# A change to a kernel

A Trainium2 kernel in Tile. Each change is traced through the code before it is run; then its result is given, and at the end why.

## The inputs

From the reference program:

~~~python
D_MODEL = 1024
BATCH = 1
SEQ = 512
DEPTH = 1
DEC_BATCH = 1
DEC_SEQ = 64
PAST_LEN = 512
CHUNK = 64
D_A = D_MODEL
D_B = D_MODEL
CONV_A_WIDTH = 3
CONV_B_WIDTH = 31
D_FF = 2816
D_IN = 3 * D_A + 2 * D_B + 2 * D_MODEL
EPS = 1e-6
kernel_name = "hybrid_streaming_conv_encoder_step"
_drawn_inputs = setup_inputs
def setup_inputs(seed: int = 0) -> dict:
    key = jax.random.key(seed)
    k = jax.random.split(key, 24)
    f32 = jnp.float32
    def nrm(kk, shape, scale):
        return jax.random.normal(kk, shape, f32) * scale
    def gain(kk, shape):
        return 1.0 + 0.02 * jax.random.normal(kk, shape, f32)
    L = DEPTH
    return {
        "x_prompt": nrm(k[0], (BATCH, SEQ, D_MODEL), 1.0),
        "x_sample": nrm(k[1], (DEC_BATCH, DEC_SEQ, D_MODEL), 1.0),
        "cache_conv_a": nrm(k[2], (L, DEC_BATCH, CONV_A_WIDTH - 1, D_A), 1.0),
        "cache_conv_b": nrm(k[3], (L, DEC_BATCH, CONV_B_WIDTH - 1, D_B), 1.0),
        "ffn1_norm": gain(k[4], (L, D_MODEL)),
        "ffn1_w_gate_up": nrm(k[5], (L, D_MODEL, 2 * D_FF), D_MODEL ** -0.5),
        "ffn1_w_down": nrm(k[6], (L, D_FF, D_MODEL), D_FF ** -0.5),
        "mix_norm": gain(k[7], (L, D_MODEL)),
        "w_in": nrm(k[8], (L, D_MODEL, D_IN), D_MODEL ** -0.5),
        "conv_a_w": nrm(k[9], (L, CONV_A_WIDTH, D_A), CONV_A_WIDTH ** -0.5),
        "conv_b_w": nrm(k[10], (L, CONV_B_WIDTH, D_B), CONV_B_WIDTH ** -0.5),
        "conv_b_bias": nrm(k[11], (L, D_B), 0.02),
        "conv_b_ln_g": gain(k[12], (L, D_B)),
        "conv_b_ln_b": nrm(k[13], (L, D_B), 0.02),
        "w_a_out": nrm(k[14], (L, D_A, D_MODEL), D_A ** -0.5),
        "w_b_out": nrm(k[15], (L, D_B, D_MODEL), D_B ** -0.5),
        "w_out": nrm(k[16], (L, D_MODEL, D_MODEL), D_MODEL ** -0.5),
        "ffn2_norm": gain(k[17], (L, D_MODEL)),
        "ffn2_w_gate_up": nrm(k[18], (L, D_MODEL, 2 * D_FF), D_MODEL ** -0.5),
        "ffn2_w_down": nrm(k[19], (L, D_FF, D_MODEL), D_FF ** -0.5),
        "final_norm": gain(k[20], (D_MODEL,)),
    }
def setup_inputs(seed=0):
    import zlib
    import numpy as np
    out = dict(_drawn_inputs(seed))
    spreads = {}
    factors = {'ffn1_norm': 4.79,
     'conv_b_bias': 5.01,
     'conv_b_ln_g': 46.387,
     'conv_b_ln_b': 45.075,
     'ffn2_norm': 8.0,
     'final_norm': 8.704,
     'cache_conv_a': 5.662}
    for name, (base, spread) in spreads.items():
        noise = np.random.default_rng([zlib.crc32(name.encode()), seed]).standard_normal(out[name].shape)
        drawn = base * np.exp(spread * noise) if base else spread * noise
        out[name] = __import__('jax').numpy.asarray(drawn.astype(out[name].dtype))
    for name, factor in factors.items():
        out[name] = (out[name] * factor).astype(out[name].dtype)
    return out
~~~

## The kernel

This version passes the check below.

~~~python
from contextlib import ExitStack
import concourse.bass as bass
import concourse.tile as tile
from concourse import mybir
from concourse._compat import with_exitstack
F32 = mybir.dt.float32
F32R = mybir.dt.float32r
I32 = mybir.dt.int32
AF = mybir.ActivationFunctionType
ALU = mybir.AluOpType
P = 128
D = 1024
KT = D // P
DFF = 2816
FT = DFF // P
SEQ = 512
DSEQ = 64
T = SEQ + DSEQ
H = T // 2
EPS = 1e-6
WA, WB = 3, 31
HA, HB = WA - 1, WB - 1
LA = HA + SEQ + HA + DSEQ
LB = HB + SEQ + HB + DSEQ
R_N1, R_NM, R_N2, R_NF = 0, 1, 2, 3
R_CA = 4
R_CB = R_CA + WA
R_BIAS = R_CB + WB
R_LG, R_LB = R_BIAS + 1, R_BIAS + 2
R_HA = R_LB + 1
R_HB = R_HA + HA
NPAR = R_HB + HB
NHIST = 2 * HB + 2 * HA
GROUPS = (range(0, FT // 2), range(FT // 2, FT))
LATE = range(5, KT)
HALVES = ((0, H), (H, T))
LATE_SPANS = (((0, 320),), ((320, T),))
FIRST_KS = (1, 3, 4)
WARM = 10
RS = 0.703952253
LN_AT = 4
POOL_TAPS = (4,) + 6 * (13,) + (9,)
class Ordered:
    def __init__(self, tc, engine):
        self.tc, self.engine = tc, engine
    def __getattr__(self, op):
        fn = getattr(self.engine, op)
        def call(*args, **kwargs):
            return self.tc.keep_in_program_order(fn(*args, **kwargs))
        return call
@with_exitstack
def tile_encoder_step(
    ctx: ExitStack,
    tc: tile.TileContext,
    x, params, ffn1_gu, ffn1_dn, w_in, w_a_out, w_b_out, w_out, ffn2_gu, ffn2_dn,
    y, hist,
):
    nc = tc.nc
    pe, dve, sca, pool = (
        Ordered(tc, e) for e in (nc.tensor, nc.vector, nc.scalar, nc.gpsimd)
    )
    cpool = ctx.enter_context(tc.tile_pool(name="cpool", bufs=1))
    wraw = ctx.enter_context(tc.tile_pool(name="wraw", bufs=3))
    wsp = ctx.enter_context(tc.tile_pool(name="wsp", bufs=3))
    act = ctx.enter_context(tc.tile_pool(name="act", bufs=38))
    conv = ctx.enter_context(tc.tile_pool(name="conv", bufs=KT))
    tmp = ctx.enter_context(tc.tile_pool(name="tmp", bufs=4))
    rpool = ctx.enter_context(tc.tile_pool(name="rpool", bufs=1))
    mmps = ctx.enter_context(tc.tile_pool(name="mmps", bufs=4, space=bass.MemoryType.PSUM))
    uid = [0]
    def nm(s):
        uid[0] += 1
        return f"{s}_{uid[0]}"
    def atile(dt=F32, n=T):
        return act.tile([P, 640], dt, tag="act", name=nm("act"))[:, :n]
    def wtile(tag, dt=F32, n=LB):
        return conv.tile([P, LB], dt, tag=tag, name=nm(tag), bufs=2)[:, :n]
    def ctile():
        return conv.tile([P, T], F32, tag="c", name=nm("c"))
    def ttile(dt=F32):
        return tmp.tile([P, T], dt, tag="tmp", name=nm("tmp"))
    def psum2():
        return mmps.tile([P, 2, 512], F32, tag="mm", name=nm("mm"))
    def halves(ap):
        return ap.rearrange("p (s n) -> p s n", s=2)
    def half(ap, s):
        return ap[:, s * H : (s + 1) * H]
    ones = cpool.tile([P, P], F32, tag="ones", name="ones")
    pool.memset(ones, 1.0)
    ones_r = cpool.tile([P, P], F32R, tag="ones_r", name="ones_r")
    eps = cpool.tile([P, 1], F32, tag="eps", name="eps")
    pool.memset(eps, EPS)
    prm_src = params.rearrange("p (r j) -> p r j", j=KT)
    gains = cpool.tile([P, R_CA, KT], F32, tag="gains", name="gains")
    sca.dma_start(gains, prm_src[:, :R_CA, :])
    prm = cpool.tile([P, NPAR - R_CA, KT], F32, tag="prm", name="prm")
    hst = cpool.tile([P, KT, NHIST], F32, tag="hst", name="hst")
    X = [cpool.tile([P, T], F32, tag=f"x{j}", name=f"x{j}") for j in range(KT)]
    def table(func):
        t = cpool.tile([P, 1], F32, tag="table", name=nm("table"))
        sca.activation(t, eps, func)
    sca.copy(ones_r, ones)
    warm = psum2()
    for _ in range(WARM):
        pe.matmul(warm[:, 0, :P], ones, ones, start=True, stop=True)
    def par(j, r, n=1):
        return gains[:, r : r + n, j] if r < R_CA else prm[:, r - R_CA : r - R_CA + n, j]
    class Stream:
        def __init__(self, ahead):
            self.src, self.ready, self.ahead, self.done = [], {}, ahead, 0
        def add(self, w, row0, k, col0, kept=False):
            ap = w[0, row0 : row0 + k * P, col0 : col0 + P].rearrange("(k p) n -> p k n", p=P)
            self.src.append((ap, k, kept))
            return len(self.src) - 1
        def prep(self, low=dve):
            n = self.done
            self.done += 1
            ap, k, kept = self.src[n]
            raw = wraw.tile([P, KT, P], F32, tag="raw", name=nm("raw"))[:, :k, :]
            nc.sync.dma_start(raw, ap)
            if kept:
                hi, lo = (
                    (atile(F32R, k * P) if kept is True else wtile(kept, F32R, k * P)).rearrange(
                        "p (k n) -> p k n", n=P
                    )
                    for _ in range(2)
                )
            else:
                hi, lo = (
                    wsp.tile([P, KT, P], F32R, tag=t, name=nm(t))[:, :k, :] for t in ("whi", "wlo")
                )
            sca.copy(hi, raw)
            low.tensor_tensor(lo, raw, hi.bitcast(F32), op=ALU.subtract)
            self.ready[n] = (hi, lo)
        def get(self, n):
            while self.done < min(len(self.src), n + 1 + self.ahead):
                self.prep()
            return self.ready.pop(n)
    ws = Stream(2)
    plan = {}
    def plan_tile(name, w, row0, ks, col0, kept=False):
        plan[name] = []
        for i, k in enumerate(ks):
            at = kept[i] if isinstance(kept, tuple) else kept
            plan[name].append(ws.add(w, row0, k, col0, kept=at))
            row0 += k * P
    FIRST = [("f1", "g", 0), ("f1", "u", 0), ("f1", "g", 1)]
    def gu_col(part, i):
        return i * P + (DFF if part == "u" else 0)
    def plan_ffn(f, gu, dn):
        for g, grp in enumerate(GROUPS):
            for i in grp:
                for part in "gu":
                    if (f, part, i) not in plan:
                        plan_tile((f, part, i), gu, 0, (KT,), gu_col(part, i))
            for j in range(KT):
                if f == "f2" and g == 1 and j in LATE:
                    ks, kept = (4, 4, 3), True if j < KT - 1 else ("w", "wp", "pt")
                else:
                    ks, kept = (6, 5), False
                plan_tile((f, "d", g, j), dn, grp[0] * P, ks, j * P, kept=kept)
    for name in FIRST:
        plan[name] = []
    row = 0
    for k in FIRST_KS:
        for name in FIRST:
            plan[name].append(ws.add(ffn1_gu, row, k, gu_col(*name[1:]), kept=True))
        row += k * P
    plan_ffn("f1", ffn1_gu, ffn1_dn)
    for j in range(KT):
        for b in (4, 3):
            plan_tile(("p", b, j), w_in, 0, (KT,), b * D + j * P)
    for j in range(KT):
        for b in (1, 2, 0):
            plan_tile(("p", b, j), w_in, 0, (KT,), b * D + j * P)
    for j in range(KT):
        plan_tile(("p", 5, j), w_in, 0, (KT,), 5 * D + j * P)
        plan_tile(("ya", j), w_a_out, 0, (KT,), j * P)
    for j in range(KT):
        plan_tile(("p", 6, j), w_in, 0, (KT,), 6 * D + j * P)
    for j in range(KT):
        plan_tile(("yb", j), w_b_out, 0, (KT,), j * P)
    for j in range(KT):
        plan_tile(("o", j), w_out, 0, (KT,), j * P)
    plan_ffn("f2", ffn2_gu, ffn2_dn)
    def mm(ps, w, kk, xs, first, last, spans=HALVES):
        (whi, wlo), (xh, xl) = w, xs
        for n, (a, b) in enumerate(((whi, xh), (whi, xl), (wlo, xh))):
            for s, (i, e) in enumerate(spans):
                pe.matmul(
                    ps[:, s, : e - i], a[:, kk, :], b[:, i:e],
                    start=first and n == 0, stop=last and n == 2,
                )
    def chunks(name):
        got = []
        for n in plan[name]:
            w = ws.get(n)
            got += [(w, kk) for kk in range(ws.src[n][1])]
        return got
    pool_taps, dve_taps = [], []
    portion = [0, 0, 0]
    def fill(n_dve, n_pool=0):
        for _ in range(min(n_pool, len(pool_taps))):
            if dve_taps and pool_taps[0][0] > dve_taps[0][0] + 1:
                break
            pool_taps.pop(0)[1]()
        for _ in range(min(n_dve, len(dve_taps))):
            if pool_taps and pool_taps[0][0] <= dve_taps[0][0]:
                break
            dve_taps.pop(0)[1]()
    early = {}
    def product(name, xs):
        if name in early:
            return early.pop(name)[:, :, :H]
        ps = psum2()
        fill(portion[0])
        k = 0
        for n in plan[name]:
            w = ws.get(n)
            for kk in range(ws.src[n][1]):
                mm(ps, w, kk, xs[k], k == 0, k == len(xs) - 1)
                k += 1
        fill(*portion[1:])
        return ps[:, :, :H]
    def high(v):
        hi = atile(F32R)
        sca.copy(hi, v)
        return hi
    def low(v, hi):
        lo = atile(F32R)
        dve.tensor_tensor(lo, v, hi.bitcast(F32), op=ALU.subtract)
        return lo
    def split(v):
        hi = high(v)
        return hi, low(v, hi)
    def split_scaled(v, g):
        hi, lo = atile(F32R), atile(F32R)
        sca.activation(hi, v, AF.Copy, scale=g)
        dve.scalar_tensor_tensor(lo, v, g, hi.bitcast(F32), op0=ALU.mult, op1=ALU.subtract)
        return hi, lo
    class Sum:
        def __init__(self):
            self.acc = rpool.tile([P, T], F32, tag="acc", name=nm("acc"), bufs=2)
            self.n, self.last, self.pending, self.terms = 0, None, [], None
        def square(self, v, by=sca, span=slice(0, T)):
            self.n += 1
            out = (self.acc if self.n == 1 else ttile())[:, span]
            if by is sca:
                by.activation(out, v[:, span], AF.Square)
            else:
                by.tensor_tensor(out, v[:, span], v[:, span], op=ALU.mult)
            if self.n == KT:
                self.last = out
            elif self.n > 1:
                self.pending.append((out, span))
        def add(self, e):
            if self.pending:
                v, span = self.pending.pop(0)
                e.tensor_tensor(self.acc[:, span], self.acc[:, span], v, op=ALU.add)
        def plain(self, v):
            self.n += 1
            if self.n == 1:
                pool.tensor_copy(self.acc, v)
            elif self.n < KT:
                pool.tensor_tensor(self.acc, self.acc, v, op=ALU.add)
            else:
                self.last = v
        def gather(self, span=slice(0, T)):
            acc, hi, lo = (v[:, span] for v in (self.acc, ttile(F32R), ttile(F32R)))
            dve.tensor_tensor(acc, acc, self.last, op=ALU.add)
            sca.copy(hi, acc)
            dve.tensor_tensor(lo, acc, hi.bitcast(F32), op=ALU.subtract)
            self.terms = [(ones_r, hi), (ones_r, lo)]
        def total(self, spans=HALVES):
            p = psum2()
            span = slice(spans[0][0], spans[-1][1])
            terms = self.terms or [(ones, self.acc[:, span]), (ones, self.last)]
            for s, (i, e) in enumerate(spans):
                for n, (one, v) in enumerate(terms):
                    pe.matmul(
                        p[:, s, : e - i], one, v[:, i - span.start : e - span.start],
                        start=n == 0, stop=n == 1,
                    )
            n = spans[0][1] - spans[0][0]
            return p[:, :, :n] if len(spans) == 2 else p[:, 0, :n]
    def rstd(total, spans=HALVES):
        a, t = ttile(), ttile()
        r = rpool.tile([P, T], F32, tag="r", name=nm("r"), bufs=2)
        tot = total.total(spans)
        span = slice(spans[0][0], spans[-1][1])
        dve.tensor_scalar(
            halves(a) if len(spans) == 2 else a[:, span], tot, 1.0 / D, EPS,
            op0=ALU.mult, op1=ALU.add,
        )
        each = [(r[:, i:e], a[:, i:e], t[:, i:e]) for i, e in spans]
        steps = (
            lambda y, a, t: dve.tensor_scalar(
                y.bitcast(I32), a.bitcast(I32), -0.5, 1595932665.0, op0=ALU.mult, op1=ALU.add
            ),
            lambda y, a, t: dve.scalar_tensor_tensor(
                t, y, -RS, y, op0=ALU.mult, op1=ALU.mult
            ),
            lambda y, a, t: dve.tensor_tensor(t, t, a, op=ALU.mult),
            lambda y, a, t: dve.scalar_tensor_tensor(
                y, t, 2.38924456 * RS, y, op0=ALU.add, op1=ALU.mult
            ),
            lambda y, a, t: dve.tensor_tensor(t, y, y, op=ALU.mult),
            lambda y, a, t: dve.tensor_tensor(a, t, a, op=ALU.mult),
            lambda y, a, t: dve.tensor_scalar(t, a, 0.375, -1.25, op0=ALU.mult, op1=ALU.add),
            lambda y, a, t: dve.tensor_tensor(t, t, a, op=ALU.mult),
            lambda y, a, t: dve.scalar_tensor_tensor(y, t, 1.875, y, op0=ALU.add, op1=ALU.mult),
        )
        for step in steps:
            for y, x, v in each:
                step(y, x, v)
        return r
    ss = Sum()
    xg = []
    def load(j):
        nc.sync.dma_start(X[j], x[j * P : (j + 1) * P, :])
    def begin(j):
        xg.append(split_scaled(X[j], par(j, R_N1)))
    def weights(lo=dve):
        for _ in FIRST:
            ws.prep(lo)
    def squares(*js):
        for j in js:
            ss.square(X[j], pool if j in (0, 2, 4) else sca)
    load(0)
    begin(0)
    squares(0)
    weights()
    load(1)
    begin(1)
    weights()
    load(2)
    load(3)
    begin(2)
    begin(3)
    squares(1, 2)
    weights(pool)
    for j in range(4, KT):
        load(j)
    ss.add(dve)
    ss.add(dve)
    squares(3)
    begin(4)
    begin(5)
    ss.add(dve)
    squares(5, 4)
    ss.add(dve)
    ss.add(dve)
    begin(6)
    begin(7)
    squares(6, 7)
    ss.add(dve)
    for _ in range(3):
        ws.prep(pool)
    nc.sync.dma_start(prm, prm_src[:, R_CA:, :])
    table(AF.Silu)
    first = {name: psum2() for name in FIRST}
    firstw = {}
    for name in FIRST:
        firstw[name] = []
        for n in plan[name]:
            w = ws.ready.pop(n)
            firstw[name] += [(w, kk) for kk in range(ws.src[n][1])]
    for k in range(KT):
        if k == KT - 1:
            R1 = rstd(ss)
        for name in FIRST:
            w, kk = firstw[name][k]
            mm(first[name], w, kk, xg[k], k == 0, k == KT - 1)
    early.update(first)
    def update(j, ps):
        dve.scalar_tensor_tensor(halves(X[j]), ps, 0.5, halves(X[j]), op0=ALU.mult, op1=ALU.add)
    def ffn(f, xg, sums, finish, R=None):
        for g, grp in enumerate(GROUPS):
            hs = []
            for i in grp:
                t = ttile()
                ps = product((f, "g", i), xg)
                if R is None:
                    R = rstd(sums)
                dve.tensor_tensor(halves(t), ps, halves(R), op=ALU.mult)
                sca.activation(t, t, AF.Silu)
                pool.tensor_tensor(t, t, R, op=ALU.mult)
                ps = product((f, "u", i), xg)
                dve.tensor_tensor(halves(t), ps, halves(t), op=ALU.mult)
                hs.append(split(t))
            if g == 0:
                for j in range(KT):
                    update(j, product((f, "d", g, j), hs))
            else:
                finish(hs)
    def finish1(hs):
        for j in range(KT):
            update(j, product(("f1", "d", 1, j), hs))
            nxg.append(split_scaled(X[j], par(j, R_NM)))
            nss.square(X[j])
            nss.add(pool)
    nss, nxg = Sum(), []
    ffn("f1", xg, ss, finish1, R1)
    ss, xg = nss, nxg
    ss.gather()
    def gated(name, xs, t, dst, h):
        ps = product(name, xs)
        for d0, s, n0, n in ((h, 0, 0, H), (h + H, 1, 0, SEQ - H), (2 * h + SEQ, 1, SEQ - H, DSEQ)):
            dve.tensor_tensor(
                dst[:, d0 : d0 + n], ps[:, s, n0 : n0 + n], t[:, s * H + n0 : s * H + n0 + n],
                op=ALU.mult,
            )
    def history(dst, h, j, r_h, col):
        pool.memset(dst[:, :h], 0.0)
        pool.tensor_copy(dst[:, h + SEQ : 2 * h + SEQ], par(j, r_h, h))
    def keep_history(src, h, length, j, col):
        pool.tensor_copy(hst[:, j, col : col + h], src[:, SEQ : SEQ + h])
        pool.tensor_copy(hst[:, j, col + h : col + 2 * h], src[:, length - h : length])
    lnsum = Sum()
    R = None
    C = []
    def taps_of(j, G):
        N = LB - HB
        w, n_pool = [], POOL_TAPS[j]
        def tap(k):
            gk, t = G[:, k : k + N], par(j, R_CB + k)
            n = k - n_pool
            if k == 0:
                w.append(wtile("wp", n=N))
                sca.activation(w[0], gk, AF.Identity, scale=t, bias=par(j, R_BIAS))
            elif n < 0:
                v = wtile("pt", n=N)
                sca.activation(v, gk, AF.Copy, scale=t)
                pool.tensor_tensor(w[0], w[0], v, op=ALU.add)
            elif n < 2:
                w.append(wtile("w", n=N))
                if n == 0:
                    dve.scalar_tensor_tensor(w[1], gk, t, w[0], op0=ALU.mult, op1=ALU.add)
                else:
                    dve.tensor_scalar(w[2], gk, t, None, op0=ALU.mult)
            else:
                v = w[1 + n % 2]
                dve.scalar_tensor_tensor(v, gk, t, v, op0=ALU.mult, op1=ALU.add)
        def total():
            c = ctile()
            for o, i, n in ((0, 0, SEQ), (SEQ, HB + SEQ, DSEQ)):
                dve.tensor_tensor(
                    c[:, o : o + n], w[1][:, i : i + n], w[2][:, i : i + n], op=ALU.add
                )
            lnsum.plain(c)
            C.append(c)
        for k in range(WB):
            (pool_taps if k < n_pool else dve_taps).append((j, lambda k=k: tap(k)))
        dve_taps.append((j, total))
    portion[:] = 1, 3, 3
    for j in range(KT):
        t = ttile()
        ps = product(("p", 4, j), xg)
        if R is None:
            R = rstd(ss)
        dve.tensor_tensor(halves(t), ps, halves(R), op=ALU.mult)
        sca.activation(t, t, AF.Sigmoid)
        pool.tensor_tensor(t, t, R, op=ALU.mult)
        G = atile(F32, LB)
        history(G, HB, j, R_HB, 0)
        gated(("p", 3, j), xg, t, G, HB)
        keep_history(G, HB, LB, j, 0)
        taps_of(j, G)
    R2 = rpool.tile([P, T], F32, tag="r2", name="r2")
    pool.tensor_tensor(R2, R, R, op=ALU.mult)
    AB = []
    for j in range(KT):
        portion[:] = 1, 2, 3
        t = ttile()
        ps = product(("p", 1, j), xg)
        dve.tensor_tensor(halves(t), ps, halves(R2), op=ALU.mult)
        G = atile(F32, LA)
        history(G, HA, j, R_HA, 2 * HB)
        portion[:] = 2, 2, 3
        gated(("p", 2, j), xg, t, G, HA)
        portion[:] = 1, 2, 3
        keep_history(G, HA, LA, j, 2 * HB)
        N = LA - HA
        w = atile(F32, N)
        sca.activation(w, G[:, 0:N], AF.Copy, scale=par(j, R_CA))
        for k in range(1, WA):
            dve.scalar_tensor_tensor(
                w, G[:, k : k + N], par(j, R_CA + k), w, op0=ALU.mult, op1=ALU.add
            )
        ps = product(("p", 0, j), xg)
        a = ttile()
        dve.tensor_tensor(halves(a), ps, halves(R), op=ALU.mult)
        for o, i, n in ((0, 0, SEQ), (SEQ, HA + SEQ, DSEQ)):
            dve.tensor_tensor(a[:, o : o + n], a[:, o : o + n], w[:, i : i + n], op=ALU.mult)
        AB.append(split(a))
    sca.dma_start(hist.rearrange("(j p) n -> p j n", p=P), hst)
    M, SGB, BA = [], [], []
    def center(j, mu):
        dve.tensor_tensor(C[j], C[j], mu, op=ALU.subtract)
        var.square(C[j])
        var.add(pool)
    def swish(i, RL, sig={}):
        if i < KT:
            dve.tensor_tensor(C[i], C[i], RL, op=ALU.mult)
            sig[i] = ttile()
            sca.activation(sig[i], C[i], AF.Sigmoid, scale=par(i, R_LG), bias=par(i, R_LB))
        j = i - 1
        if 0 <= j < KT:
            dve.tensor_scalar(
                C[j], C[j], par(j, R_LG), par(j, R_LB), op0=ALU.mult, op1=ALU.add
            )
            dve.tensor_tensor(sig[j], sig[j], C[j], op=ALU.mult)
            BA.append(high(sig[j]))
        j = i - 2
        if 0 <= j < KT:
            BA[j] = (BA[j], low(sig[j], BA[j]))
    portion[:] = 2, 3, 3
    for j in range(KT):
        if j == LN_AT:
            fill(len(dve_taps), len(pool_taps))
            lnsum.gather()
        if j == LN_AT + 3:
            RL = rstd(var)
            dve_taps += [(KT, lambda i=i: swish(i, RL)) for i in range(KT + 2)]
            portion[:] = 0, 1, 0
        t = ttile()
        ps = product(("p", 5, j), xg)
        dve.tensor_tensor(halves(t), ps, halves(R), op=ALU.mult)
        sca.activation(t, t, AF.Sigmoid)
        if j == LN_AT + 2:
            var.gather()
        if j == LN_AT:
            mu = ttile()
            sca.mul(halves(mu), lnsum.total(), 1.0 / D)
            var = Sum()
            dve_taps += [(KT, lambda i=i: center(i, mu)) for i in range(KT)]
            portion[:] = 0, 2, 0
        ps = product(("ya", j), AB)
        if j < KT - 2:
            m = atile()
        else:
            m = wtile("w", n=T)
        dve.tensor_tensor(halves(m), ps, halves(t), op=ALU.mult)
        M.append(m)
    for j in range(KT):
        sg = wtile(("wp", "pt")[j // 2], n=T) if j < 4 else ctile()
        ps = product(("p", 6, j), xg)
        dve.tensor_tensor(halves(sg), ps, halves(R), op=ALU.mult)
        sca.activation(sg, sg, AF.Sigmoid)
        SGB.append(sg)
    fill(len(dve_taps))
    MS = []
    for j in range(KT):
        ps = product(("yb", j), BA)
        dve.tensor_tensor(halves(SGB[j]), ps, halves(SGB[j]), op=ALU.mult)
        dve.tensor_tensor(M[j], M[j], SGB[j], op=ALU.add)
        MS.append(split(M[j]))
    ss = Sum()
    xg = []
    for j in range(KT):
        ps = product(("o", j), MS)
        dve.tensor_tensor(halves(X[j]), ps, halves(X[j]), op=ALU.add)
        xg.append(split_scaled(X[j], par(j, R_N2)))
        ss.square(X[j])
        ss.add(pool)
    ss.gather()
    def finish2(hs):
        fsum = Sum()
        for j in range(LATE[0]):
            update(j, product(("f2", "d", 1, j), hs))
            fsum.square(X[j])
            fsum.add(pool)
        late = {}
        ydst = y.rearrange("(q a p) t -> q p a t", a=2, p=P)
        def put(spans, engines, pieces, queues):
            i, e = spans[0]
            n = e - i
            ys = []
            for q in range(KT // 2):
                yt = atile(n=2 * n).rearrange("p (a n) -> p a n", a=2)
                for a in range(2):
                    sca.activation(
                        yt[:, a, :], X[2 * q + a][:, i:e], AF.Copy, scale=par(2 * q + a, R_NF)
                    )
                ys.append(yt)
            RF = rstd(fsum, spans)[:, i:e]
            for n, (q, a, size) in enumerate(pieces):
                for b in range(a, a + size):
                    engines[q].tensor_tensor(ys[q][:, b, :], ys[q][:, b, :], RF, op=ALU.mult)
                queues[n % 2].dma_start(ydst[q, :, a : a + size, i:e], ys[q][:, a : a + size, :])
        for spans in LATE_SPANS:
            i, e = spans[0]
            fsum.n = LATE[0]
            for j in LATE:
                if i == 0:
                    late[j] = chunks(("f2", "d", 1, j))
                ps = psum2()
                for k, (w, kk) in enumerate(late[j]):
                    mm(ps, w, kk, hs[k], k == 0, k == len(hs) - 1, spans)
                xj = X[j][:, i:e]
                dve.scalar_tensor_tensor(
                    xj, ps[:, 0, : e - i], 0.5, xj, op0=ALU.mult, op1=ALU.add
                )
                if i > 0 and j == LATE[0]:
                    put(
                        LATE_SPANS[0], 4 * (pool,), [(q, 0, 2) for q in range(4)],
                        (nc.sync, nc.sync),
                    )
                    fsum.terms = None
                fsum.square(X[j], span=slice(i, e))
                fsum.add(dve)
            if i == 0:
                fsum.gather(slice(i, e))
        put(
            spans, (dve, pool, dve, dve),
            ((0, 0, 1), (0, 1, 1), (1, 0, 2), (2, 0, 2), (3, 0, 1), (3, 1, 1)),
            (nc.sync, sca),
        )
    ffn("f2", xg, ss, finish2)
_WEIGHTS = [
    'ffn1_w_gate_up', 'ffn1_w_down', 'w_in', 'w_a_out', 'w_b_out', 'w_out', 'ffn2_w_gate_up',
    'ffn2_w_down',
]
def kernel(**inputs):
    import numpy as _np
    import concourse.bacc as _bacc
    import concourse.tile as _tile
    from concourse import mybir as _mybir
    from concourse.bass_utils import run_bass_kernel_spmd as _run
    def rows(name):
        return _np.asarray(inputs[name]).reshape(-1, D)
    x = _np.ascontiguousarray(_np.concatenate([rows('x_prompt'), rows('x_sample')]).T)
    params = _np.concatenate([rows(n) for n in (
        'ffn1_norm', 'mix_norm', 'ffn2_norm', 'final_norm', 'conv_a_w', 'conv_b_w', 'conv_b_bias',
        'conv_b_ln_g', 'conv_b_ln_b', 'cache_conv_a', 'cache_conv_b')])
    params = _np.ascontiguousarray(
        params.reshape(NPAR, KT, P).transpose(2, 0, 1)).reshape(P, NPAR * KT)
    nc = _bacc.Bacc("TRN2", target_bir_lowering=False, num_devices=1)
    arrays, args = {}, []
    given = {'x': x, 'params': params}
    given.update((n, _np.ascontiguousarray(inputs[n])) for n in _WEIGHTS)
    for name, a in given.items():
        arrays[f"in_{name}_dram"] = a
        args.append(nc.dram_tensor(f"in_{name}_dram", a.shape, _mybir.dt.from_np(a.dtype), kind="ExternalInput").ap())
    for name, shape in (("y", (D, T)), ("hist", (D, NHIST))):
        args.append(nc.dram_tensor(f"out_{name}_dram", shape, F32, kind="ExternalOutput").ap())
    with _tile.TileContext(nc) as tc:
        tile_encoder_step(tc, *args)
    r = _run(nc, [arrays], core_ids=[0]).results[0]
    y = _np.ascontiguousarray(r["out_y_dram"].T)
    hist = _np.ascontiguousarray(r["out_hist_dram"].T)[None, None]
    b, a = 2 * HB, 2 * HB + HA
    return (
        y[None, :SEQ], y[None, SEQ:],
        hist[:, :, b:a], hist[:, :, :HB], hist[:, :, a:], hist[:, :, HB:b],
    )
~~~

## The check

Each version is built for the chip and then run in the instruction-level simulator with its race detector on. The run must end, and the outputs must be finite and agree with the reference within bounds. A version can fail by a data race, a semaphore race, a deadlock, NaN or inf, wrong values, a read of memory that it has not written, or a refusal by the build. The simulator fills memory that was never written with NaN and refuses most reads of bytes that still belong to an earlier tile. Tile gives a tile its slot at its first write; tiles of one tag take their slots in the order in which the code first writes them, while other ready work may be reordered; a deadlock over slots is found when the kernel is built. The race detector takes semaphore waits and drains, with what follows from them, as order. Queue order serves between TensorE's matmuls and transposes, except in the row-tile case below; on another engine it does not order a compute instruction's write after an earlier compute instruction's read, whatever the distance. It also counts as data races, when nothing orders them, two engines on one PSUM bank and 32-partition quadrant, reads included; two matmuls from different row tiles of one tiling mode into one bank and quadrant; and two Pool instructions in which different Q7 cores both read or both write the same 16 partitions, the cores being counted from each operand's start partition. A wait on an engine's compute instruction covers its earlier compute instructions. Most reads of SBUF or PSUM bytes last written under another tensor's name are refused, padding included.

## Change 1, to the kernel above

~~~diff
--- before.py
+++ after.py
@@ -38,16 +38,32 @@
 FIRST_KS = (1, 3, 4)
 WARM = 10
 RS = 0.703952253
-LN_AT = 4
-POOL_TAPS = (4,) + 6 * (13,) + (9,)
+NS_COL, NS_LOAD = 1 / 2.4, 32 / 2.4
+NS_EL, NS_OP = 1 / 0.96, 70
+RAW_J = 3
+AHEAD = 1500
 class Ordered:
-    def __init__(self, tc, engine):
-        self.tc, self.engine = tc, engine
+    def __init__(self, tc, engine, cost=None):
+        self.tc, self.engine, self.cost, self.time = tc, engine, cost, 0.0
     def __getattr__(self, op):
         fn = getattr(self.engine, op)
         def call(*args, **kwargs):
+            if self.cost is not None:
+                self.time += self.cost(op, args[0], args[-1])
             return self.tc.keep_in_program_order(fn(*args, **kwargs))
         return call
+def columns(ap):
+    n = 1
+    for size in ap.shape[1:]:
+        n *= size
+    return n
+def dve_cost(op, out, _):
+    n = columns(out)
+    if op == "tensor_scalar":
+        return n * NS_EL / 2 + 2 * NS_OP
+    return n * NS_EL + NS_OP * (2 if op == "scalar_tensor_tensor" else 1)
+def pe_cost(op, _, moving):
+    return columns(moving) * NS_COL + NS_LOAD
 @with_exitstack
 def tile_encoder_step(
     ctx: ExitStack,
@@ -57,7 +73,10 @@
 ):
     nc = tc.nc
     pe, dve, sca, pool = (
-        Ordered(tc, e) for e in (nc.tensor, nc.vector, nc.scalar, nc.gpsimd)
+        Ordered(tc, e, c)
+        for e, c in (
+            (nc.tensor, pe_cost), (nc.vector, dve_cost), (nc.scalar, None), (nc.gpsimd, None)
+        )
     )
     cpool = ctx.enter_context(tc.tile_pool(name="cpool", bufs=1))
     wraw = ctx.enter_context(tc.tile_pool(name="wraw", bufs=3))
@@ -74,7 +93,8 @@
     def atile(dt=F32, n=T):
         return act.tile([P, 640], dt, tag="act", name=nm("act"))[:, :n]
     def wtile(tag, dt=F32, n=LB):
-        return conv.tile([P, LB], dt, tag=tag, name=nm(tag), bufs=2)[:, :n]
+        bufs = 4 if tag == "w" else 2
+        return conv.tile([P, LB], dt, tag=tag, name=nm(tag), bufs=bufs)[:, :n]
     def ctile():
         return conv.tile([P, T], F32, tag="c", name=nm("c"))
     def ttile(dt=F32):
@@ -155,7 +175,7 @@
                         plan_tile((f, part, i), gu, 0, (KT,), gu_col(part, i))
             for j in range(KT):
                 if f == "f2" and g == 1 and j in LATE:
-                    ks, kept = (4, 4, 3), True if j < KT - 1 else ("w", "wp", "pt")
+                    ks, kept = (4, 4, 3), True if j < KT - 1 else ("w", "w", "m")
                 else:
                     ks, kept = (6, 5), False
                 plan_tile((f, "d", g, j), dn, grp[0] * P, ks, j * P, kept=kept)
@@ -197,31 +217,33 @@
             w = ws.get(n)
             got += [(w, kk) for kk in range(ws.src[n][1])]
         return got
-    pool_taps, dve_taps = [], []
-    portion = [0, 0, 0]
-    def fill(n_dve, n_pool=0):
-        for _ in range(min(n_pool, len(pool_taps))):
-            if dve_taps and pool_taps[0][0] > dve_taps[0][0] + 1:
-                break
-            pool_taps.pop(0)[1]()
-        for _ in range(min(n_dve, len(dve_taps))):
-            if pool_taps and pool_taps[0][0] <= dve_taps[0][0]:
-                break
-            dve_taps.pop(0)[1]()
+    work = []
+    behind = []
+    def fill():
+        while work and dve.time < pe.time - AHEAD:
+            work.pop(0)()
+    def take():
+        while behind:
+            ready, then = behind.pop(0)
+            dve.time = max(dve.time, ready)
+            then()
     early = {}
-    def product(name, xs):
+    def product(name, xs, then=None):
         if name in early:
             return early.pop(name)[:, :, :H]
         ps = psum2()
-        fill(portion[0])
         k = 0
         for n in plan[name]:
             w = ws.get(n)
             for kk in range(ws.src[n][1]):
                 mm(ps, w, kk, xs[k], k == 0, k == len(xs) - 1)
                 k += 1
-        fill(*portion[1:])
-        return ps[:, :, :H]
+        take()
+        if then is None:
+            dve.time = max(dve.time, pe.time)
+            return ps[:, :, :H]
+        fill()
+        behind.append((pe.time, lambda: then(ps[:, :, :H])))
     def high(v):
         hi = atile(F32R)
         sca.copy(hi, v)
@@ -260,9 +282,9 @@
         def plain(self, v):
             self.n += 1
             if self.n == 1:
-                pool.tensor_copy(self.acc, v)
+                dve.tensor_copy(self.acc, v)
             elif self.n < KT:
-                pool.tensor_tensor(self.acc, self.acc, v, op=ALU.add)
+                dve.tensor_tensor(self.acc, self.acc, v, op=ALU.add)
             else:
                 self.last = v
         def gather(self, span=slice(0, T)):
@@ -403,102 +425,118 @@
     ffn("f1", xg, ss, finish1, R1)
     ss, xg = nss, nxg
     ss.gather()
-    def gated(name, xs, t, dst, h):
-        ps = product(name, xs)
+    def gate(ps, t, dst, h):
         for d0, s, n0, n in ((h, 0, 0, H), (h + H, 1, 0, SEQ - H), (2 * h + SEQ, 1, SEQ - H, DSEQ)):
             dve.tensor_tensor(
                 dst[:, d0 : d0 + n], ps[:, s, n0 : n0 + n], t[:, s * H + n0 : s * H + n0 + n],
                 op=ALU.mult,
             )
-    def history(dst, h, j, r_h, col):
+    def history(dst, h, j, r_h):
         pool.memset(dst[:, :h], 0.0)
         pool.tensor_copy(dst[:, h + SEQ : 2 * h + SEQ], par(j, r_h, h))
     def keep_history(src, h, length, j, col):
         pool.tensor_copy(hst[:, j, col : col + h], src[:, SEQ : SEQ + h])
         pool.tensor_copy(hst[:, j, col + h : col + 2 * h], src[:, length - h : length])
+    STRETCHES = lambda h: ((0, 0, SEQ), (SEQ, h + SEQ, DSEQ))
     lnsum = Sum()
-    R = None
     C = []
     def taps_of(j, G):
         N = LB - HB
-        w, n_pool = [], POOL_TAPS[j]
+        w = [wtile("w", n=N) for _ in range(2)]
+        sca.activation(
+            w[0], G[:, :N], AF.Identity, scale=par(j, R_CB), bias=par(j, R_BIAS)
+        )
+        sca.activation(w[1], G[:, 1 : 1 + N], AF.Copy, scale=par(j, R_CB + 1))
         def tap(k):
-            gk, t = G[:, k : k + N], par(j, R_CB + k)
-            n = k - n_pool
-            if k == 0:
-                w.append(wtile("wp", n=N))
-                sca.activation(w[0], gk, AF.Identity, scale=t, bias=par(j, R_BIAS))
-            elif n < 0:
-                v = wtile("pt", n=N)
-                sca.activation(v, gk, AF.Copy, scale=t)
-                pool.tensor_tensor(w[0], w[0], v, op=ALU.add)
-            elif n < 2:
-                w.append(wtile("w", n=N))
-                if n == 0:
-                    dve.scalar_tensor_tensor(w[1], gk, t, w[0], op0=ALU.mult, op1=ALU.add)
-                else:
-                    dve.tensor_scalar(w[2], gk, t, None, op0=ALU.mult)
-            else:
-                v = w[1 + n % 2]
-                dve.scalar_tensor_tensor(v, gk, t, v, op0=ALU.mult, op1=ALU.add)
+            v = w[k % 2]
+            dve.scalar_tensor_tensor(
+                v, G[:, k : k + N], par(j, R_CB + k), v, op0=ALU.mult, op1=ALU.add
+            )
         def total():
             c = ctile()
-            for o, i, n in ((0, 0, SEQ), (SEQ, HB + SEQ, DSEQ)):
+            for o, i, n in STRETCHES(HB):
                 dve.tensor_tensor(
-                    c[:, o : o + n], w[1][:, i : i + n], w[2][:, i : i + n], op=ALU.add
+                    c[:, o : o + n], w[0][:, i : i + n], w[1][:, i : i + n], op=ALU.add
                 )
-            lnsum.plain(c)
             C.append(c)
-        for k in range(WB):
-            (pool_taps if k < n_pool else dve_taps).append((j, lambda k=k: tap(k)))
-        dve_taps.append((j, total))
-    portion[:] = 1, 3, 3
-    for j in range(KT):
-        t = ttile()
-        ps = product(("p", 4, j), xg)
+        work.extend((lambda k=k: tap(k)) for k in range(2, WB))
+        work.append(total)
+        work.append(lambda: lnsum.plain(C[j]))
+    def scaled(j, R):
+        s = ttile()
+        dve.scalar_tensor_tensor(s, X[j], par(j, R_NM), R, op0=ALU.mult, op1=ALU.mult)
+        return split(s)
+    R = None
+    xn = []
+    gates = {}
+    def gate_b(j, raw):
+        def then(ps):
+            t = gates[j] = ttile()
+            if raw:
+                dve.tensor_tensor(halves(t), ps, halves(R), op=ALU.mult)
+                sca.activation(t, t, AF.Sigmoid)
+                dve.tensor_tensor(t, t, R, op=ALU.mult)
+            else:
+                sca.activation(halves(t), ps, AF.Sigmoid)
+        return then
+    def value_b(j):
+        G = atile(F32, LB)
+        history(G, HB, j, R_HB)
+        def then(ps):
+            gate(ps, gates.pop(j), G, HB)
+            keep_history(G, HB, LB, j, 0)
+            taps_of(j, G)
+        return then
+    for j in range(KT):
+        raw = j < RAW_J
+        xs = xg if raw else xn
+        product(("p", 4, j), xs, gate_b(j, raw))
         if R is None:
             R = rstd(ss)
-        dve.tensor_tensor(halves(t), ps, halves(R), op=ALU.mult)
-        sca.activation(t, t, AF.Sigmoid)
-        pool.tensor_tensor(t, t, R, op=ALU.mult)
-        G = atile(F32, LB)
-        history(G, HB, j, R_HB, 0)
-        gated(("p", 3, j), xg, t, G, HB)
-        keep_history(G, HB, LB, j, 0)
-        taps_of(j, G)
-    R2 = rpool.tile([P, T], F32, tag="r2", name="r2")
-    pool.tensor_tensor(R2, R, R, op=ALU.mult)
+        if raw:
+            for i in range(KT * j // RAW_J, KT * (j + 1) // RAW_J):
+                xn.append(scaled(i, R))
+        product(("p", 3, j), xs, value_b(j))
+    xg = xn
     AB = []
-    for j in range(KT):
-        portion[:] = 1, 2, 3
-        t = ttile()
-        ps = product(("p", 1, j), xg)
-        dve.tensor_tensor(halves(t), ps, halves(R2), op=ALU.mult)
+    def c_of(j):
+        def then(ps):
+            t = gates[j] = ttile()
+            sca.copy(halves(t), ps)
+        return then
+    def cv_of(j):
         G = atile(F32, LA)
-        history(G, HA, j, R_HA, 2 * HB)
-        portion[:] = 2, 2, 3
-        gated(("p", 2, j), xg, t, G, HA)
-        portion[:] = 1, 2, 3
-        keep_history(G, HA, LA, j, 2 * HB)
-        N = LA - HA
-        w = atile(F32, N)
-        sca.activation(w, G[:, 0:N], AF.Copy, scale=par(j, R_CA))
-        for k in range(1, WA):
-            dve.scalar_tensor_tensor(
-                w, G[:, k : k + N], par(j, R_CA + k), w, op0=ALU.mult, op1=ALU.add
-            )
-        ps = product(("p", 0, j), xg)
-        a = ttile()
-        dve.tensor_tensor(halves(a), ps, halves(R), op=ALU.mult)
-        for o, i, n in ((0, 0, SEQ), (SEQ, HA + SEQ, DSEQ)):
-            dve.tensor_tensor(a[:, o : o + n], a[:, o : o + n], w[:, i : i + n], op=ALU.mult)
-        AB.append(split(a))
-    sca.dma_start(hist.rearrange("(j p) n -> p j n", p=P), hst)
+        history(G, HA, j, R_HA)
+        def then(ps):
+            gate(ps, gates.pop(j), G, HA)
+            keep_history(G, HA, LA, j, 2 * HB)
+            N = LA - HA
+            w = gates[j] = atile(F32, N)
+            sca.activation(w, G[:, 0:N], AF.Copy, scale=par(j, R_CA))
+            for k in range(1, WA):
+                dve.scalar_tensor_tensor(
+                    w, G[:, k : k + N], par(j, R_CA + k), w, op0=ALU.mult, op1=ALU.add
+                )
+        return then
+    def b_of(j):
+        def then(ps):
+            w, a = gates.pop(j), ttile()
+            for d0, s, n0, n, i in (
+                (0, 0, 0, H, 0), (H, 1, 0, SEQ - H, H), (SEQ, 1, SEQ - H, DSEQ, HA + SEQ)
+            ):
+                dve.tensor_tensor(
+                    a[:, d0 : d0 + n], ps[:, s, n0 : n0 + n], w[:, i : i + n], op=ALU.mult
+                )
+            AB.append(split(a))
+        return then
+    for j in range(KT):
+        for b, of in ((1, c_of), (2, cv_of), (0, b_of)):
+            product(("p", b, j), xg, of(j))
     M, SGB, BA = [], [], []
     def center(j, mu):
         dve.tensor_tensor(C[j], C[j], mu, op=ALU.subtract)
         var.square(C[j])
-        var.add(pool)
+        var.add(dve)
     def swish(i, RL, sig={}):
         if i < KT:
             dve.tensor_tensor(C[i], C[i], RL, op=ALU.mult)
@@ -514,41 +552,58 @@
         j = i - 2
         if 0 <= j < KT:
             BA[j] = (BA[j], low(sig[j], BA[j]))
-    portion[:] = 2, 3, 3
-    for j in range(KT):
-        if j == LN_AT:
-            fill(len(dve_taps), len(pool_taps))
+    def ga_of(j):
+        def then(ps):
+            t = gates[j] = ttile()
+            sca.activation(halves(t), ps, AF.Sigmoid)
+        return then
+    def ya_of(j):
+        def then(ps):
+            m = atile() if j < KT - 2 else wtile("m", n=T)
+            dve.tensor_tensor(halves(m), ps, halves(gates.pop(j)), op=ALU.mult)
+            M.append(m)
+        return then
+    stage = [0]
+    def advance():
+        nonlocal var, mu, RL
+        if stage[0] == 0 and len(C) == KT and not work:
             lnsum.gather()
-        if j == LN_AT + 3:
-            RL = rstd(var)
-            dve_taps += [(KT, lambda i=i: swish(i, RL)) for i in range(KT + 2)]
-            portion[:] = 0, 1, 0
-        t = ttile()
-        ps = product(("p", 5, j), xg)
-        dve.tensor_tensor(halves(t), ps, halves(R), op=ALU.mult)
-        sca.activation(t, t, AF.Sigmoid)
-        if j == LN_AT + 2:
-            var.gather()
-        if j == LN_AT:
+        elif stage[0] == 1:
             mu = ttile()
             sca.mul(halves(mu), lnsum.total(), 1.0 / D)
             var = Sum()
-            dve_taps += [(KT, lambda i=i: center(i, mu)) for i in range(KT)]
-            portion[:] = 0, 2, 0
-        ps = product(("ya", j), AB)
-        if j < KT - 2:
-            m = atile()
+            work.extend((lambda i=i: center(i, mu)) for i in range(KT))
+        elif stage[0] == 2 and not work:
+            var.gather()
+        elif stage[0] == 3:
+            RL = rstd(var)
         else:
-            m = wtile("w", n=T)
-        dve.tensor_tensor(halves(m), ps, halves(t), op=ALU.mult)
-        M.append(m)
-    for j in range(KT):
-        sg = wtile(("wp", "pt")[j // 2], n=T) if j < 4 else ctile()
-        ps = product(("p", 6, j), xg)
-        dve.tensor_tensor(halves(sg), ps, halves(R), op=ALU.mult)
-        sca.activation(sg, sg, AF.Sigmoid)
-        SGB.append(sg)
-    fill(len(dve_taps))
+            return
+        stage[0] += 1
+    var = mu = RL = None
+    for j in range(KT):
+        product(("p", 5, j), xg, ga_of(j))
+        advance()
+        product(("ya", j), AB, ya_of(j))
+        advance()
+    take()
+    sca.dma_start(hist.rearrange("(j p) n -> p j n", p=P), hst)
+    while stage[0] < 4:
+        while work:
+            work.pop(0)()
+        advance()
+    work.extend((lambda i=i: swish(i, RL)) for i in range(KT + 2))
+    def gb_of(j):
+        sg = wtile("w", n=T) if j < 4 else ctile()
+        def then(ps):
+            sca.activation(halves(sg), ps, AF.Sigmoid)
+            SGB.append(sg)
+        return then
+    for j in range(KT):
+        product(("p", 6, j), xg, gb_of(j))
+    while work:
+        work.pop(0)()
+    take()
     MS = []
     for j in range(KT):
         ps = product(("yb", j), BA)
~~~

### Trace

1. Hunks in order.
- Constants and `Ordered`: `LN_AT`/`POOL_TAPS` go; a Python-side clock is added for PE and DVE, plus `columns`, `dve_cost` and `pe_cost`.
- `wtile`: tag "w" gets 4 slots, others 2. Kept weights of the last late tile move to ("w","w","m").
- `fill`/`portion` become one FIFO `work`, run while `dve.time < pe.time - 1500`. `behind`/`take` defer by one product the consumer of each product that is given a `then`.
- `plain` moves from Pool to DVE.
- Conv B: every tap from 2 to 30 goes on DVE; taps 0 and 1 are two ACT writes into two "w" tiles inside `taps_of`. Gates use raw `xg` for j<3, then normalised `xn` (8 more act pairs).
- Conv A, p5, ya and p6 become deferred consumers; `advance` drives the layer norm; R2 goes.

2. Names. `cost(op, args[0], args[-1])` for matmul takes the moving operand, since start/stop are keywords. On DVE the third value is ignored. `nonlocal var, mu, RL` is legal because `var = mu = RL = None` binds them in the enclosing function. `gate_b` reads `R` only when `take` runs in product ("p",3,0), after `R = rstd(ss)`. No unbound name.

3. Space. Tags w, wp, pt used 2+2+2 slots of [128,636]; w and m now use 4+2. The total is equal, and r2 is gone. The kept weights need hi and lo for 4, 4 and 3 k-tiles: 2 w, 2 w, 2 m, at most 512 columns in 636. They fit.

4. PSUM. At j=0 the live tiles are p4's, the rstd total and p3's: three of four two-bank slots. `take` issues p4's consumer before the product after next asks for a slot. New ACT reads such as `sca.activation(halves(sg), ps, AF.Sigmoid)` read PSUM and write SBUF, both allowed by the Trainium skill's PSUM page. Nothing wrong.

5. Act slots at the front: xg 16, xn 16, G0 to G2 make 35 of 38. xg's last reader is product ("p",3,2), before further growth matters. Fine up to G3 (36).

6. Question: do four "w" slots suffice for three convolutions? `taps_of(j,G)` executes at once
`sca.activation(w[0], G[:, :N], AF.Identity, ...)` and `sca.activation(w[1], ...)`, the first writes of two "w" tiles. Their last readers are in `total()`, queued in `work` behind 29 taps. Conv 0 takes slots 0,1; conv 1 takes 2,3; conv 2 needs a slot of conv 0. So conv 0's `total` must be issued early enough. The number of work items issued by then has to be computed.

7. Clock constants. A product has 8 k × 3 × 2 = 48 matmuls of 288 columns: 48 × (120 + 13.3) = 6.40 us. One `prep` per product costs DVE 1024 × 1.0417 + 70 = 1.14 us. A tap has N = 606: 631 + 140 = 0.77 us. After finish1, `dve.time = max(dve.time, pe.time)` and then update, split_scaled and gather put DVE about 2.8 us ahead. Set P=0, D=2.8.

8. Run by hand.
- p4 j=0: D=3.9, P=6.4. `behind` was empty. rstd: P=6.9, DVE adds 0.44 + 2×3.38 = 7.2, so D=11.2. Two `scaled` at 1.41 give D=14.0.
- p3 j=0: D=15.1, P=13.3; gate_b(0) adds 1.34, D=16.5. `work` is empty.
- p4 j=1: D=17.6, P=19.7; `take` runs value_b(0): gate 0.81, D=18.4; taps_of(0) queues 31 items and takes w slots 0,1. Limit 18.2: no tap. Three `scaled`: D=22.6.
- p3 j=1: D=23.8, P=26.1; gate: D=25.1; limit 24.6: no tap.
- p4 j=2: D=26.3, P=32.5; value_b(1): D=27.1; taps_of(1) takes slots 2,3. Limit 31.0: 6 taps, D=31.7. Three `scaled`: D=35.9.
- p3 j=2: D=37.1, P=38.9; gate: D=38.4; limit 37.4: none.
- p4 j=3: D=39.5, P=45.3; `take` runs value_b(2), and taps_of(2) issues its two ACT writes.

Six of conv 0's 31 items have been issued. Starting with D=0 would add about four more, so rounding cannot rescue 31.

9. Does the wait resolve by itself? The ACT activation on conv 2's w[0] waits for a slot whose release needs conv 0's `total`. After it, `fill` issues taps up to limit 43.8: about 5, reaching 11. Those read G0 and conv 0's w tiles and can run. Next comes product ("p",3,3): `ws.get` calls `prep`, which issues `sca.copy(hi, raw)` and then `low.tensor_tensor(lo, raw, hi.bitcast(F32), ...)` on DVE. Both engines pass through `keep_in_program_order`. The copy stands behind the blocked activation on ACT; the DVE subtract needs the copy; conv 0's `total` stands behind that subtract on DVE. Cycle: w activation → total(0) → lo subtract → hi copy → w activation.

10. Could an existing free slot break it? Kept weights using "w" are only for the late f2 tiles, much later. All four slots belong to conv 0 and conv 1, both unfinished, and `work` is FIFO so conv 1 cannot finish first. Could the copy be exempt? It is called on `sca`, the ordered wrapper. `low` defaults to `dve`, also ordered. The cycle stands. The old code avoided holding such a pile: its `fill` tied tap issue to fixed portions and wrote each new conv's tiles from inside the queued taps, not ahead of them.

11. Remaining places, briefly. The tmp ring: rstd's a and t, the `scaled` s tiles and gate tiles all get their readers issued soon after; nothing more is needed for the forecast. The sums moved to DVE keep the same operands and order. Later act pressure (xn 16, AB 16, M 6 = 38, with unfinished G's) looks like a second place for a slot deadlock, but it is met after the first. The values: `xn` holds x·gain·rstd, so dropping R on later gates is algebraically consistent; for j<3 the R factors remain as `t*R`.

12. Weighing. The slot cycle on tag "w" at taps_of(2) follows from program order and a wide count margin (6 of 31 items), and no schedule avoids it, since both ACT and DVE are kept in order. Slot deadlocks are found when the kernel is built, so this would come before any race or value check. The forecast is a deadlock.

Verdict before the run: it deadlocks (chance of passing: 4 in 100).

### Result

The version deadlocked.

~~~text
DeadlockException: Deadlock detected!
Tile w_502_4716 (needed by I-4718, InstActivation from kernel.py::53) is waiting for a slot of tag 'w' of pool 'conv' (bufs=4); all of that tag's slots are held by w_460_4422, w_461_4423, w_481_4566, w_482_4567.
Tile raw_524_4931 (needed by I-4932, InstDMACopy from kernel.py::140) is waiting for a slot of tag 'raw' of pool 'wraw' (bufs=3); all of that tag's slots are held by raw_506_4729, raw_511_4793, raw_518_4866.
If the tiles on a line above must be live at the same time, raise bufs= for their tag or give some of them another tag.
  line 702, in kernel: with _tile.TileContext(nc) as tc:
~~~

## Trying a fix

Steps 6 to 9 found it. `w_502_4716`, for `I-4718`, is conv 2's first tile; `w_460_4422`, `w_461_4423`, `w_481_4566` and `w_482_4567` belong to convs 0 and 1. The `raw_524_4931` line follows from it. The two first writes must join `work`, behind earlier totals.

~~~diff
--- before.py
+++ after.py
@@ -443,9 +443,11 @@
     def taps_of(j, G):
         N = LB - HB
-        w = [wtile("w", n=N) for _ in range(2)]
-        sca.activation(
-            w[0], G[:, :N], AF.Identity, scale=par(j, R_CB), bias=par(j, R_BIAS)
-        )
-        sca.activation(w[1], G[:, 1 : 1 + N], AF.Copy, scale=par(j, R_CB + 1))
+        w = []
+        def start():
+            w.extend(wtile("w", n=N) for _ in range(2))
+            sca.activation(
+                w[0], G[:, :N], AF.Identity, scale=par(j, R_CB), bias=par(j, R_BIAS)
+            )
+            sca.activation(w[1], G[:, 1 : 1 + N], AF.Copy, scale=par(j, R_CB + 1))
         def tap(k):
             v = w[k % 2]
@@ -460,4 +462,5 @@
                 )
             C.append(c)
+        work.append(start)
         work.extend((lambda k=k: tap(k)) for k in range(2, WB))
         work.append(total)
~~~

`work` is FIFO, so each `start` follows every earlier `total`, and four w slots suffice. The hidden risk is tag act: xn 16, AB 16 and M 6 fill all 38, so no conv B `G` may live at M[5]. By the clock constants, `work` empties around the tenth product of the p5/ya loop, while M[5] is written in the thirteenth. The tmp ring peaks at four and the swish items free C ahead of sg. A pass is likely. Chance of passing: 86 in 100.

The patched version passed the check.

The run confirms that queued first writes end the deadlock and that no slot deadlock over act, tmp or C followed; it was not on a chip. It does not confirm the clock estimate of the tenth product. The patch cures the fault and keeps the FIFO and the clock. It gives up issuing a convolution's two activations ahead of its turn: its first tap on DVE now directly follows them in issue order. No other place needs mending.

## Why change 1 failed

A tile takes its slot at its first write, and an engine kept in order cannot pass a blocked instruction. So no reader that must release a slot may stand, through data or the in-order engines, behind the write that needs that slot. The rule comes from the stated check and `keep_in_program_order`. In the passing kernel each convolution's "w" tiles were first written inside queued DVE taps, after the previous convolution's `total`.

On a chip. The build stops while the instructions are being ordered, so no program exists and nothing reaches a chip.

The trace in hindsight. The forecast was right, with the right cause. Steps 6, 8 and 9 decided it, and they hold. Recounting gives 29 taps, 6.40 us per product, 0.77 us per tap and 3.38 us per rstd half. The message confirms the four holders and the waiting activation; it prints neither the subtract nor the `total` edges, so those rest on the code. Step 11 passed over the tmp ring on a general remark without counting. Its suspicion about act slots did not come true: the patched version built with act at 38 and tmp at 4. The clock issues the queued taps early enough for the unfinished G tiles to be gone in time.

To carry over. When deferred work replaces fixed portions, find for each tag the first write and the last reader, and count how many tiles are opened before the oldest one's last reader is issued. If the opening write is eager and the reader queued, follow the in-order engines for a cycle.
